# Gate loads moved into freed halves of the recurrent rows, with new timing for gate, residual and input-transpose work

A Trainium2 kernel in Tile, reviewed for correctness before it was run.

## The reference

~~~python
import math
import jax, jax.numpy as jnp
from jax import lax
import numpy as np
D_MODEL = 1024
BATCH = 1
SEQ = 1024
DEPTH = 1
DEC_BATCH = 8
DEC_SEQ = 4
PAST_LEN = 4096
PAGE_SIZE = 128
N_HEADS = 8
KV_HEADS = 2
GROUP = N_HEADS // KV_HEADS
HEAD_DIM = 64
Q_W = N_HEADS * HEAD_DIM
KV_W = KV_HEADS * HEAD_DIM
WINDOW = 128
REL_BUCKETS = 32
REL_MAX_DIST = 128
D_RNN = D_MODEL
RNN_BLOCKS = 16
RNN_BS = D_RNN // RNN_BLOCKS
CONV_W = 4
RG_C = 8.0
D_FF = 4 * D_MODEL
PLE_DIM = 256
EPS = 1e-6
NEG_INF = -1e30
IN_SIZES = (Q_W, KV_W, KV_W, D_RNN, D_RNN, D_MODEL, D_MODEL)
IN_COLS = sum(IN_SIZES)
IN_SPLITS = [int(s) for s in np.cumsum(IN_SIZES)[:-1]]
kernel_name = "hybrid_swa_sink_rglru_decode_step"
def rmsnorm(x, g):
    xf = x.astype(jnp.float32)
    y = xf * lax.rsqrt(jnp.mean(xf * xf, axis=-1, keepdims=True) + EPS) * g.astype(jnp.float32)
    return y.astype(x.dtype)
def rel_bucket(dist):
    n = jnp.maximum(dist, 0)
    max_exact = REL_BUCKETS // 2
    nf = jnp.maximum(n, 1).astype(jnp.float32)
    large = max_exact + (jnp.log(nf / max_exact) / math.log(REL_MAX_DIST / max_exact)
                         * (REL_BUCKETS - max_exact)).astype(jnp.int32)
    large = jnp.minimum(large, REL_BUCKETS - 1)
    return jnp.where(n < max_exact, n, large)
def window_attend(q, k, v, key_valid, sinks, rel_bias):
    B, N, Tq, H, Dh = q.shape
    Tk = k.shape[2]
    qg = q.reshape(B, N, Tq, KV_HEADS, GROUP, Dh)
    logits = jnp.einsum('bnqkgd,bnskd->bnkgqs', qg, k).astype(jnp.float32) * (Dh ** -0.5)
    dist = jnp.arange(Tq)[:, None] + (Tk - Tq) - jnp.arange(Tk)[None, :]
    bias = rel_bias[rel_bucket(dist)].astype(jnp.float32)
    bias = jnp.transpose(bias, (2, 0, 1)).reshape(KV_HEADS, GROUP, Tq, Tk)
    mask = (dist >= 0) & (dist <= WINDOW)
    mask = mask & key_valid[:, None, None, None, :]
    logits = jnp.where(mask, logits + bias, NEG_INF)
    sink = sinks.astype(jnp.float32).reshape(KV_HEADS, GROUP, 1, 1)
    m = jnp.maximum(jnp.max(logits, axis=-1, keepdims=True), sink)
    e = jnp.exp(logits - m)
    probs = e / (jnp.sum(e, axis=-1, keepdims=True) + jnp.exp(sink - m))
    out = jnp.einsum('bnkgqs,bnskd->bnqkgd', probs.astype(v.dtype), v)
    return out.reshape(B, N, Tq, H * Dh)
def causal_conv(x, prev, w, b):
    T = x.shape[1]
    xp = jnp.concatenate([prev.astype(x.dtype), x], axis=1)
    y = b + sum(w[j] * xp[:, j:j + T] for j in range(CONV_W))
    return y, xp[:, -(CONV_W - 1):]
def rglru(x, h0, wa, ba, wx, bx, lam):
    B, T, _ = x.shape
    xb = x.reshape(B, T, RNN_BLOCKS, RNN_BS)
    r = jax.nn.sigmoid((jnp.einsum('btnd,nde->btne', xb, wa).reshape(B, T, D_RNN) + ba).astype(jnp.float32))
    i = jax.nn.sigmoid((jnp.einsum('btnd,nde->btne', xb, wx).reshape(B, T, D_RNN) + bx).astype(jnp.float32))
    log_a = -RG_C * jax.nn.softplus(-lam.astype(jnp.float32)) * r
    a = jnp.exp(log_a)
    bterm = jnp.sqrt(-jnp.expm1(2.0 * log_a)) * (i * x.astype(jnp.float32))
    bterm = bterm.at[:, 0].add(a[:, 0] * h0.astype(jnp.float32))
    def combine(c1, c2):
        a1, b1 = c1
        a2, b2 = c2
        return a1 * a2, a2 * b1 + b2
    _, h = lax.associative_scan(combine, (a, bterm), axis=1)
    return h, h[:, -1]
def layer(x, p, k_past, v_past, conv_prev, h0, rel_bias, lw):
    B, T, _ = x.shape
    xn = rmsnorm(x, lw['norm1_g'])
    proj = xn @ lw['w_in']
    q, k, v, xr, gr, ga_logit, gr_logit = jnp.split(proj, IN_SPLITS, axis=-1)
    q = rmsnorm(q.reshape(B, T, N_HEADS, HEAD_DIM), lw['q_norm_g'])
    k = rmsnorm(k.reshape(B, T, KV_HEADS, HEAD_DIM), lw['k_norm_g'])
    v = v.reshape(B, T, KV_HEADS, HEAD_DIM)
    if k_past is None:
        nb = T // WINDOW
        qb = q.reshape(B, nb, WINDOW, N_HEADS, HEAD_DIM)
        kb = k.reshape(B, nb, WINDOW, KV_HEADS, HEAD_DIM)
        vb = v.reshape(B, nb, WINDOW, KV_HEADS, HEAD_DIM)
        kk = jnp.concatenate([jnp.concatenate([jnp.zeros_like(kb[:, :1]), kb[:, :-1]], axis=1), kb], axis=2)
        vv = jnp.concatenate([jnp.concatenate([jnp.zeros_like(vb[:, :1]), vb[:, :-1]], axis=1), vb], axis=2)
        key_valid = (jnp.arange(nb)[:, None] > 0) | (jnp.arange(2 * WINDOW)[None, :] >= WINDOW)
        att = window_attend(qb, kk, vv, key_valid, lw['sinks'], rel_bias).reshape(B, T, Q_W)
        k_all, v_all = k, v
        conv_prev = jnp.zeros((B, CONV_W - 1, D_RNN), x.dtype)
        h0 = jnp.zeros((B, D_RNN), jnp.float32)
    else:
        k_all = jnp.concatenate([k_past.astype(k.dtype), k], axis=1)
        v_all = jnp.concatenate([v_past.astype(v.dtype), v], axis=1)
        key_valid = jnp.ones((1, k_all.shape[1]), bool)
        att = window_attend(q[:, None], k_all[:, None], v_all[:, None], key_valid,
                            lw['sinks'], rel_bias)[:, 0]
    new_k = k_all[:, -WINDOW:]
    new_v = v_all[:, -WINDOW:]
    xc, new_conv = causal_conv(xr, conv_prev, lw['conv_w'], lw['conv_b'])
    h, h_last = rglru(xc, h0, lw['rg_wa'], lw['rg_ba'], lw['rg_wx'], lw['rg_bx'], lw['rg_lambda'])
    rnn = (h.astype(x.dtype) * jax.nn.gelu(gr)) @ lw['w_o_rnn']
    mix = (jax.nn.sigmoid(ga_logit) * (att @ lw['w_o_attn']) + jax.nn.sigmoid(gr_logit) * rnn) @ lw['w_out']
    x = x + mix
    hmid = jax.nn.relu(rmsnorm(x, lw['norm2_g']) @ lw['w_up'])
    x = x + (hmid * hmid) @ lw['w_down']
    gate = jax.nn.sigmoid(rmsnorm(x, lw['ple_norm_g']) @ lw['w_ple_gate'])
    x = x + gate * (p.astype(x.dtype) @ lw['w_ple'])
    return x, new_k, new_v, new_conv, h_last
def setup_inputs(seed: int = 0) -> dict:
    key = jax.random.key(seed)
    ks = jax.random.split(key, 32)
    f32 = jnp.float32
    def nrm(k, shape, scale=1.0):
        return jax.random.normal(k, shape, f32) * scale
    def gain(k, n):
        return 1.0 + 0.02 * jax.random.normal(k, (DEPTH, n), f32)
    u = jax.random.uniform(ks[20], (DEPTH, D_RNN), f32, minval=0.9, maxval=0.999)
    a0 = u ** (1.0 / RG_C)
    return {
        'x_prompt': nrm(ks[0], (BATCH, SEQ, D_MODEL)),
        'x_sample': nrm(ks[1], (DEC_BATCH, DEC_SEQ, D_MODEL)),
        'cache_k_win': nrm(ks[2], (DEPTH, DEC_BATCH, WINDOW, KV_HEADS, HEAD_DIM)),
        'cache_v_win': nrm(ks[3], (DEPTH, DEC_BATCH, WINDOW, KV_HEADS, HEAD_DIM)),
        'state_conv': nrm(ks[4], (DEPTH, DEC_BATCH, CONV_W - 1, D_RNN)),
        'state_h': nrm(ks[5], (DEPTH, DEC_BATCH, D_RNN), 0.5),
        'p_prompt': nrm(ks[6], (DEPTH, BATCH, SEQ, PLE_DIM)),
        'p_sample': nrm(ks[7], (DEPTH, DEC_BATCH, DEC_SEQ, PLE_DIM)),
        'rel_bias': nrm(ks[8], (REL_BUCKETS, N_HEADS), 0.2),
        'norm1_g': gain(ks[9], D_MODEL),
        'w_in': nrm(ks[10], (DEPTH, D_MODEL, IN_COLS), D_MODEL ** -0.5),
        'q_norm_g': gain(ks[11], HEAD_DIM),
        'k_norm_g': gain(ks[12], HEAD_DIM),
        'sinks': nrm(ks[13], (DEPTH, N_HEADS), 0.5),
        'w_o_attn': nrm(ks[14], (DEPTH, Q_W, D_MODEL), Q_W ** -0.5),
        'conv_w': nrm(ks[15], (DEPTH, CONV_W, D_RNN), CONV_W ** -0.5),
        'conv_b': nrm(ks[16], (DEPTH, D_RNN), 0.02),
        'rg_wa': nrm(ks[17], (DEPTH, RNN_BLOCKS, RNN_BS, RNN_BS), RNN_BS ** -0.5),
        'rg_ba': nrm(ks[18], (DEPTH, D_RNN), 0.02),
        'rg_wx': nrm(ks[19], (DEPTH, RNN_BLOCKS, RNN_BS, RNN_BS), RNN_BS ** -0.5),
        'rg_bx': nrm(ks[21], (DEPTH, D_RNN), 0.02),
        'rg_lambda': jnp.log(a0) - jnp.log1p(-a0),
        'w_o_rnn': nrm(ks[22], (DEPTH, D_RNN, D_MODEL), D_RNN ** -0.5),
        'w_out': nrm(ks[23], (DEPTH, D_MODEL, D_MODEL), D_MODEL ** -0.5),
        'norm2_g': gain(ks[24], D_MODEL),
        'w_up': nrm(ks[25], (DEPTH, D_MODEL, D_FF), D_MODEL ** -0.5),
        'w_down': nrm(ks[26], (DEPTH, D_FF, D_MODEL), D_FF ** -0.5),
        'ple_norm_g': gain(ks[27], D_MODEL),
        'w_ple_gate': nrm(ks[28], (DEPTH, D_MODEL, D_MODEL), D_MODEL ** -0.5),
        'w_ple': nrm(ks[29], (DEPTH, PLE_DIM, D_MODEL), PLE_DIM ** -0.5),
    }
def reference(x_prompt, x_sample, cache_k_win, cache_v_win, state_conv, state_h, p_prompt, p_sample,
              rel_bias, norm1_g, w_in, q_norm_g, k_norm_g, sinks, w_o_attn, conv_w, conv_b,
              rg_wa, rg_ba, rg_wx, rg_bx, rg_lambda, w_o_rnn, w_out, norm2_g, w_up, w_down,
              ple_norm_g, w_ple_gate, w_ple):
    xp, xs = x_prompt, x_sample
    kp_l, vp_l, cp_l, hp_l, ksl, vsl, csl, hsl = [], [], [], [], [], [], [], []
    for i in range(DEPTH):
        lw = dict(norm1_g=norm1_g[i], w_in=w_in[i], q_norm_g=q_norm_g[i], k_norm_g=k_norm_g[i],
                  sinks=sinks[i], w_o_attn=w_o_attn[i], conv_w=conv_w[i], conv_b=conv_b[i],
                  rg_wa=rg_wa[i], rg_ba=rg_ba[i], rg_wx=rg_wx[i], rg_bx=rg_bx[i],
                  rg_lambda=rg_lambda[i], w_o_rnn=w_o_rnn[i], w_out=w_out[i], norm2_g=norm2_g[i],
                  w_up=w_up[i], w_down=w_down[i], ple_norm_g=ple_norm_g[i],
                  w_ple_gate=w_ple_gate[i], w_ple=w_ple[i])
        xp, kp, vp, cp, hp = layer(xp, p_prompt[i], None, None, None, None, rel_bias, lw)
        xs, kss, vss, css, hss = layer(xs, p_sample[i], cache_k_win[i], cache_v_win[i],
                                       state_conv[i], state_h[i], rel_bias, lw)
        kp_l.append(kp); vp_l.append(vp); cp_l.append(cp); hp_l.append(hp)
        ksl.append(kss); vsl.append(vss); csl.append(css); hsl.append(hss)
    return (xp, xs,
            jnp.stack(kp_l), jnp.stack(vp_l), jnp.stack(cp_l), jnp.stack(hp_l),
            jnp.stack(ksl), jnp.stack(vsl), jnp.stack(csl), jnp.stack(hsl))
_drawn_inputs = setup_inputs
def setup_inputs(seed=0):
    import zlib
    import numpy as np
    out = dict(_drawn_inputs(seed))
    spreads = {}
    factors = {'rel_bias': 4.062,
     'norm1_g': 2.838,
     'q_norm_g': 8.0,
     'k_norm_g': 3.1,
     'sinks': 54.423,
     'rg_ba': 8.0,
     'rg_bx': 8.0,
     'norm2_g': 3.349,
     'ple_norm_g': 64.0}
    for name, (base, spread) in spreads.items():
        noise = np.random.default_rng([zlib.crc32(name.encode()), seed]).standard_normal(out[name].shape)
        drawn = base * np.exp(spread * noise) if base else spread * noise
        out[name] = __import__('jax').numpy.asarray(drawn.astype(out[name].dtype))
    for name, factor in factors.items():
        out[name] = (out[name] * factor).astype(out[name].dtype)
    return out
~~~

## The kernel before

This version deadlocked:

~~~text
DeadlockException: Deadlock detected!
Tile sig_6423 (needed by I-6424, InstDMACopy from kernel.py::897) is waiting for a slot of tag 'e4' of pool 'ev' (bufs=1); all of that tag's slots are held by gl_4466.
Tile acc_6786 (needed by I-6787, InstMatmult from kernel.py::1222) is waiting for a slot of tag 'acc' (without tag= or offset=, a tile's tag is its name) of pool 'acc' (bufs=4); all of that tag's slots are held by acc_6649, acc_6677, acc_6711, acc_6749.
If the tiles on a line above must be live at the same time, raise bufs= for their tag or give some of them another tag.
  line 1356, in kernel: with _tile.TileContext(nc) as tc:
~~~

Parts that the change does not touch are left out, as marked.

~~~python
import heapq
import math
from collections import deque
from contextlib import ExitStack
from itertools import chain
import numpy as np
import concourse.bass as bass
import concourse.tile as tile
from concourse import mybir
from concourse._compat import with_exitstack
F32 = mybir.dt.float32
F32R = mybir.dt.float32r
AF = mybir.ActivationFunctionType
ALU = mybir.AluOpType
P = 128
D = 1024
KT = D // P
NP = 1024
NB, NT = 8, 4
NS = NB * NT
T = NP + NS
CW = T // 3
CH = [(c * CW, CW) for c in range(3)]
TH, CQ = T // 2, T // 4
H, G, HD, WIN = 8, 2, 64, 128
QW, KVW = 512, 128
FF = 4096
PLE = 256
EPS = 1e-6
NEG = -1e30
UL = 384
OFF_K, OFF_V = QW, QW + KVW
OFF_XR = QW + 2 * KVW
OFF_GR, OFF_GA, OFF_GRL = OFF_XR + D, OFF_XR + 2 * D, OFF_XR + 3 * D
# ... lines 35 to 69 left out
def trunk(ctx: ExitStack, tc: tile.TileContext, I, O):
    nc = tc.nc
    PE, ACT, DVE, POOL, SP = nc.tensor, nc.scalar, nc.vector, nc.gpsimd, nc.sync
# ... lines 73 to 76 left out
    pool = lambda name, bufs=1, **kw: ctx.enter_context(tc.tile_pool(name=name, bufs=bufs, **kw))
# ... lines 78 to 81 left out
    first_ab, first_e, first_c, early = (tc.tile_pool(name=n, bufs=1, side=s) for n, s in
# ... lines 83 to 86 left out
    class big:
        @staticmethod
        def tile(shape, dtype, tag, name):
            return homes[tag[0]].tile(shape, dtype, tag=tag, name=name)
    spill = pool("spill", space=bass.MemoryType.DRAM)
    single = ExitStack()
    pm = single.enter_context(tc.tile_pool(name="pm", bufs=4, space=bass.MemoryType.PSUM))
    po = single.enter_context(tc.tile_pool(name="po", bufs=4, space=bass.MemoryType.PSUM))
    def main_bank():
        return pm.tile([P, 512], F32, tag="m", name="m")
    def bank():
        return po.tile([P, 512], F32, tag="o", name="o")
# ... lines 99 to 102 left out
    def fetch():
        if coming:
            load, split = coming.popleft()
            raws.append((load(), split))
    def divide():
        if raws:
            raw, split = raws.popleft()
            ready.append(split(raw))
            fetch()
    def weights():
        divide()
        return ready.popleft()
    def split_w(raw, nk, low=DVE, high=ACT.copy):
        hi = wpool.tile([P, KT, P], F32R, tag="wh", name="wh")
        lo = wpool.tile([P, KT, P], F32R, tag="wl", name="wl")
# ... lines 118 to 120 left out
    def raw_tile():
        return wpool.tile([P, KT, P], F32, tag="wraw", name="wraw")
    def use_w(w, c0, nk=KT, r0=0, low=DVE, high=ACT.copy):
        def load():
            raw = raw_tile()
            SP.dma_start(raw[:, :nk, :], w[r0:r0 + nk * P, c0:c0 + P].rearrange("(k p) c -> p k c", p=P))
            return raw
        coming.append((load, lambda raw: split_w(raw, nk, low, high)))
    def use_w_q(w, j):
        def load():
# ... lines 131 to 134 left out
            return raw
        coming.append((load, lambda raw: split_w(raw, KT)))
    def use_w_att(w, c0):
        def load():
# ... lines 139 to 142 left out
            return raw
        coming.append((load, lambda raw: split_w(raw, 4)))
    def use_w_rg(j):
        def load():
# ... lines 147 to 153 left out
        def split(wr):
            rg = big.tile([P, 4, P], F32R, tag="d5", name="rg")
            ACT.copy(rg[:, 0:2, :], wr)
            POOL.tensor_tensor(rg[:, 2:4, :], wr, f32(rg[:, 0:2, :]), op=ALU.subtract)
            return rg[:, 0:2, :], rg[:, 2:4, :]
        coming.append((load, split))
    w_in = I["w_in"][0]
    GA_ORDER = (5, 0, 6, 4, 1, 2, 3, 7)
# ... lines 162 to 202 left out
    ident = const.tile([P, P], F32, name="ident")
    blk = const1.tile([P, P], F32R, name="blk")
# ... lines 205 to 207 left out
    xa = big.tile([P, KT, T], F32R, tag="a", name="xa")
    xb = big.tile([P, KT, T], F32R, tag="b", name="xb")
    g1 = big.tile([P, T], F32, tag="e5", name="g1")
# ... lines 211 to 214 left out
    cx = [big.tile([P, 4, T], F32, tag=f"c{i}", name=f"cx{i}") for i in range(2)]
    xin = [cx[1][:, t, :D] for t in range(4)]
    xin += [big.tile([P, T], F32, tag=f"e{t}", name="xt")[:, :D] for t in range(3)]
# ... lines 218 to 224 left out
    sums, root, tmp = (const1.tile([P, 9], F32, name=n) for n in ("sums", "root", "tmp"))
# ... lines 226 to 260 left out
    hg = const.tile([P, 2], F32, name="hg")
    qg, kg = hg[:, 0:1], hg[:, 1:2]
    sink = const.tile([P, H], F32, name="sink")
    vec = const.tile([P, 80], F32, name="vec")
    vec_at = {"g2": 0, "g3": 8, "cw": 16, "cb": 48, "ba": 56, "bx": 64, "lam": 72}
    def load_vectors():
        SP.dma_start(sink, I["sinks"][0].partition_broadcast(P))
        SP.dma_start(smask, I["c_smask"])
        vrow = const1.tile([P, P], F32, name="vrow")
        for key, name in (("g2", "norm2_g"), ("g3", "ple_norm_g"), ("cw", "conv_w"), ("cb", "conv_b"),
# ... lines 271 to 273 left out
            SP.dma_start(vrow[vec_at[key]:vec_at[key] + src.shape[0], :], src)
        yield 4
        ps = bank()
        PE.transpose(ps[:, :80], vrow[:80, :], ident[:80, :80])
        DVE.tensor_copy(vec, ps[:, :80])
    qh = big.tile([P, 4, T], F32R, tag="c0", name="qh")
    ql = big.tile([P, 4, T], F32R, tag="c1", name="ql")
    kh = [big.tile([P, T], F32R, tag=f"d{g}", name=f"kh{g}") for g in range(G)]
    kl = [big.tile([P, T], F32R, tag=f"d{2 + g}", name=f"kl{g}") for g in range(G)]
    knew = const1.tile([P, NS], F32, name="knew")
    qnew = const1.tile([P, 4, NS], F32, name="qnew")
    vnew = const1.tile([NS, P], F32, name="vnew")
    def project_normalised(tag, gain, dest):
        raw = big.tile([P, T], F32, tag=tag, name="raw")
        def epilogue(c, t0, n, ps):
            i = project_normalised.count
            project_normalised.count += 1
            f = big.tile([P, 3, CW], F32, tag=("d6", "d7", "e4", "e5")[i % 2 if i < 4 else (i - 2) % 4], name="hn")
            parts = big.tile([P, 2, CW], F32R, tag=SQUARE_TAGS[i], name="parts")
# ... lines 293 to 298 left out
            def rest():
# ... lines 300 to 304 left out
                ACT.activation(r, r, AF.Exp, scale=-0.5)
                yield 1
                newton(r, ms, sq)
                DVE.scalar_tensor_tensor(x, x, gain, r, op0=ALU.mult, op1=ALU.mult)
                yield 1
                dest(c, t0, n, x)
            flow.run(rest(), 3 if 3 <= i < 10 else 2)
        return epilogue
    project_normalised.count = 0
    SQUARE_TAGS = ("e3", "e7", "e3", "e2", "e0", "e1", "e3", "e0", "e1", "e6", "e0", "e1", "e7", "e2", "e7")
# ... lines 315 to 327 left out
    def window_out(last, new, which):
# ... lines 329 to 331 left out
        w = const1.tile([P, 2, P], F32, tag="win", name="win", bufs=2)
# ... lines 333 to 340 left out
    s_dram = spill.tile([KT, P, T], F32, name="s_dram")
    def gate_r(j):
        st = stream.tile([P, T], F32, tag="st", name="sgr")
        linear(xnk, KT,
               lambda c, t0, n, ps: ACT.copy(st[:, t0:t0 + n], ps))
        SP.dma_start(s_dram[j], st)
    def put_q(j):
        def put(c, t0, n, qn):
# ... lines 349 to 356 left out
    relb = const1.tile([64, H], F32, name="relb")
    POOL.memset(relb, 0.0)
    POOL.memset(relb[32:33, :], NEG)
    sel = stream.tile([64, UL], F32, tag="st", name="sel")
    by_dist = const1.tile([H, UL], F32, tag="sb", name="by_dist")
    rev = spill.tile([H, P * UL], F32, name="rev")
    NK = WIN + NS
    smask = const1.tile([P, NS], F32, name="smask")
    sk = const1.tile([P, G], F32, name="sk")
# ... lines 366 to 373 left out
    def biases():
        for g in range(G):
            b = big.tile([P, 4, 2 * WIN], F32, tag=f"e{g}", name=f"bias{g}")
            SP.dma_start(b, rev[4 * g:4 * g + 4, WIN - 1:WIN - 1 + P * (UL - 1)]
                         .rearrange("h (q u) -> q h u", u=UL - 1)[:, :, :2 * WIN])
            bias.append(b)
        few = stream.tile([NT * 4, G, WIN + NT + 1], F32, tag="st", name="few")
        for t in range(NT):
# ... lines 382 to 384 left out
        each = stream.tile([NT * 4, NB, NT * 4], F32, tag="st", name="each")
        POOL.tensor_copy(each, ident[:NT * 4, :NT * 4].unsqueeze(1).to_broadcast([NT * 4, NB, NT * 4]))
        yield 2
        nonlocal sb
        sb = const1.tile([P, G, NK], F32, tag="sb", name="sb")
# ... lines 390 to 397 left out
    vt = stream.tile([P, T], F32, tag="st", name="vt")
# ... lines 399 to 416 left out
    held = []
    hold = lambda *a: held.append(a)
    def release(put):
        put(*held.pop(0))
# ... lines 421 to 471 left out
    vs = [big.tile([P, 8, P], F32R, tag=f"d{4 + g}", name="vs") for g in range(G)]
    def turn_v():
        for h in range(2):
# ... lines 475 to 478 left out
            for g in range(G):
# ... lines 480 to 482 left out
                DVE.tensor_tensor(v[:, :, other], pv[:, :, o], f32(v[:, :, o]), op=ALU.subtract)
            yield 1
        window_out(vt[:, NP - WIN:NP], vt[:, NP:], "v")
    flow.run(turn_v(), 1)
# ... lines 487 to 490 left out
    def attend():
        def logits(g, b):
# ... lines 493 to 496 left out
            m, nm, den, es = (const1.tile([P, 4], F32, tag=f"{n}{g}", name=n, bufs=2) for n in ("mx", "nm", "den", "es"))
            S = big.tile([P, 4, 2 * WIN], F32, tag=f"e{2 + g}", name="S")
# ... lines 499 to 519 left out
        def turn(g, b, S):
            ph = big.tile([P, 2, 512], F32R, tag=f"e{4 + 2 * g}", name="ph")
            pl = big.tile([P, 2, 512], F32R, tag=f"e{5 + 2 * g}", name="pl")
# ... lines 523 to 544 left out
        sums = big.tile([P, 4 * WIN], F32, tag="d7", name="sums")
        S = [None] * G
        for g in range(G):
            S[g] = logits(g, 0)
            yield 1
        for b in range(8):
            parts = [None] * G
            for g in range(G):
# ... lines 553 to 555 left out
                if b < 7:
                    S[g] = logits(g, b + 1)
                yield 1
            for g in range(G):
                values(g, b, parts[g])
            if b < 7:
                yield 1
        keep(7)
    def attend_samples():
        ck = big.tile([P, NB, P], F32, tag="e7", name="ck")
        cv = big.tile([P, NB, P], F32, tag="e6", name="cv")
        SP.dma_start(ck, I["cache_k_win"][0].rearrange("s w g d -> w s (g d)"))
        SP.dma_start(cv, I["cache_v_win"][0].rearrange("s w g d -> w s (g d)"))
        e4 = big.tile([P, T], F32, tag="e4", name="e4")
        S = e4[:, :G * NK].rearrange("p (g k) -> p g k", g=G)
# ... lines 571 to 574 left out
        for g in range(G):
            go = slice(g * HD, (g + 1) * HD)
            z = big.tile([P, D], F32, tag=f"e{2 + g}", name="qz")
# ... lines 578 to 582 left out
            for s in range(NB):
                POOL.tensor_copy(z[go, s * step:s * step + NT * 4].rearrange("p (t j) -> p t j", t=NT), src[:, s])
            qz.append(z)
        yield 2
        kt = big.tile([P, NB, P], F32, tag="e5", name="kt")
        for h in range(2):
# ... lines 589 to 591 left out
            ACT.copy(kt[:, 4 * h:4 * h + 4, :], ps.rearrange("p (s w) -> p s w", s=4))
        yield 1
        m, nm, den, es = (const1.tile([P, G], F32, tag="s" + n, name=n) for n in ("mx", "nm", "den", "es"))
        for g in range(G):
# ... lines 596 to 607 left out
            DVE.tensor_scalar(S[:, g, :], S[:, g, :], den[:, c], None, op0=ALU.mult)
            yield 1 + g
        ps = bank()
        for g in range(G):
# ... lines 612 to 614 left out
        DVE.tensor_copy(ptn[:NS], ps[:NS, 2 * P:].rearrange("p (g k) -> p g k", g=G))
        yield 1
        ps = bank()
        PE.matmul(ps[:, :2 * P], vnew, ptn[:NS], start=True, stop=True)
        pv = ps[:, 2 * P:].rearrange("p (g k) -> p g k", g=G)
        for s in range(NB):
            if s == NB // 2:
                yield 1
            PE.matmul(pv[:, :, s * 16:(s + 1) * 16], cv[:, s, :], pt[:, :, s * 16:(s + 1) * 16], start=True, stop=True)
        yield 1
        for g in range(G):
            go = slice(g * HD, (g + 1) * HD)
# ... lines 627 to 639 left out
    lt = const1.tile([P, 5, KT], F32, name="lt")
    la, ls, lz, lz2, lp = (lt[:, i, :] for i in range(5))
    nc8, nc16, pc8 = (const1.tile([P, KT], F32, name=n) for n in ("nc8", "nc16", "pc8"))
    def decay():
        DVE.tensor_scalar(la, lam, -1.0, None, op0=ALU.mult)
        DVE.tensor_tensor(ls, la, lam, op=ALU.max)
        ACT.activation(ls, ls, AF.Sigmoid, scale=-1.0)
        POOL.tensor_scalar(lz, ls, -1.0, 2.0, op0=ALU.mult, op1=ALU.add)
        yield 1
        DVE.reciprocal(lz, lz)
        POOL.tensor_tensor(lz, lz, ls, op=ALU.mult)
        POOL.tensor_tensor(lz2, lz, lz, op=ALU.mult)
        POOL.tensor_scalar(lp, lz2, 1.0 / 17, 1.0 / 15, op0=ALU.mult, op1=ALU.add)
        for d in (13, 11, 9, 7, 5, 3, 1):
            POOL.tensor_tensor(lp, lp, lz2, op=ALU.mult)
            POOL.tensor_scalar(lp, lp, 1.0 / d, None, op0=ALU.add)
            if d in (11, 5):
                yield 1
        POOL.tensor_tensor(lp, lp, lz, op=ALU.mult)
        DVE.tensor_scalar(la, la, 0.0, 8.0, op0=ALU.max, op1=ALU.mult)
# ... lines 660 to 664 left out
    srow = stream.tile([P, T], F32, tag="st", name="srow")
    SP.dma_start(srow[:24, :D], I["state_conv"][0].rearrange("s w d -> (s w) d"))
    SP.dma_start(srow[24:32, :D], I["state_h"][0])
    state = const1.tile([P, KT, 36], F32, name="state")
# ... lines 669 to 675 left out
    for j in range(KT):
        gate_r(j)
    rnn, open_gates = [], {}
    a_dram = spill.tile([KT, P, T], F32, name="a_dram")
    def recur(j):
        xr = big.tile([P, T], F32, tag="d6", name="xr")
        xsp = const1.tile([P, NB, 7], F32, tag="xsp", name="xsp", bufs=2)
# ... lines 683 to 691 left out
        xc = big.tile([P, T], F32, tag="d0", name="xc")
# ... lines 693 to 701 left out
        gl = big.tile([P, T], F32, tag=f"e{j}", name="gl")
        def gates():
            divide()
            rg = ready.popleft()
            xhl = [big.tile([P, T], F32R, tag=f"d{1 + 2 * b}", name="xhl") for b in range(2)]
            for b, low in enumerate((POOL, DVE)):
                o, other = halves(b)
                ACT.copy(xhl[b][o], xc[o])
                low.tensor_tensor(xhl[b][other], xc[o], f32(xhl[b][o]), op=ALU.subtract)
            yield 3
            wh, wl = rg
            rt = big.tile([P, T], F32, tag="d2", name="rt")
            it = big.tile([P, T], F32, tag="d4", name="it")
            for c, (t0, n) in enumerate(CH):
                t = slice(t0, t0 + n)
                for b in range(2):
# ... lines 718 to 720 left out
                    PE.matmul(ps, wl[:, b, :], xhl[b][:, t], start=False, stop=True)
                    ACT.activation(rt[o, t], ps[o], AF.Sigmoid, bias=col("ba", j)[o])
                    ACT.activation(it[o, t], ps[other], AF.Sigmoid, bias=col("bx", j)[o])
                if c == 1:
                    yield 1
            a = big.tile([P, T], F32, tag="d7", name="a")
            a2 = big.tile([P, T], F32, tag="d1", name="a2")
# ... lines 728 to 730 left out
            POOL.tensor_tensor(it, it, xc, op=ALU.mult)
            yield 1
            DVE.scalar_tensor_tensor(rt, a2, 1.0, rt, op0=ALU.add, op1=ALU.mult)
            yield 1
            ACT.activation(rt, rt, AF.Sqrt)
            DVE.tensor_tensor(rt, rt, it, op=ALU.mult)
            a0 = a[:, NP:].rearrange("p (s t) -> p s t", t=NT)[:, :, 0]
            b0 = rt[:, NP:].rearrange("p (s t) -> p s t", t=NT)[:, :, 0]
            ah = const1.tile([P, NB], F32, tag="ah", name="ah")
# ... lines 740 to 742 left out
            DVE.tensor_tensor_scan(a, a, rt, 0.0, op0=ALU.mult, op1=ALU.add)
            yield 1
            POOL.tensor_copy(state[:, j, 35:36], a[:, NP - 1:NP])
            POOL.tensor_copy(state[:, j, 24:32], a[:, NP:].rearrange("p (s t) -> p s t", t=NT)[:, :, NT - 1])
            POOL.tensor_tensor(gl, a, gl, op=ALU.mult)
            rnn.append(gl)
        flow.run(gates(), 1)
        linear(xnk, KT,
               lambda c, t0, n, ps: ACT.activation(gl[:, t0:t0 + n], ps, AF.Gelu_apprx_tanh))
        st = stream.tile([P, T], F32, tag="st", name="sga")
# ... lines 753 to 756 left out
        else:
            linear(xnk, KT,
                   lambda c, t0, n, ps: ACT.activation(st[:, t0:t0 + n], ps, AF.Sigmoid))
            open_gates[GA_ORDER[KT - 1 - j]] = st
    x_dram = spill.tile([KT, P, T], F32, name="x_dram")
    def turn_x():
        def load(j):
            xi = big.tile([P, T], F32, tag="e7", name="xi")[:, :D].rearrange("p (t d) -> p t d", t=8)
            xj = const.tile([NS, P], F32, tag="xj", name="xj")
            SP.dma_start(xi, xp[:, j * P:(j + 1) * P].rearrange("(t p) d -> p t d", p=P))
            SP.dma_start(xj, xs[:, j * P:(j + 1) * P])
            return xi, xj
        xi, xj = load(0)
        yield 3
        for j in range(KT):
            xo = big.tile([P, T], F32, tag="e6", name="xo")
            for h in range(2):
                ps = bank()
                for t in range(4):
                    PE.transpose(ps[:, t * P:(t + 1) * P], xi[:, 4 * h + t, :], ident)
                ACT.copy(xo[:, h * 512:(h + 1) * 512], ps)
                if h == 0:
                    yield 1
            ps = bank()
            PE.transpose(ps[:, :NS], xj, ident[:NS, :NS])
            ACT.copy(xo[:, NP:], ps[:, :NS])
            if j + 1 < KT:
                xi, xj = load(j + 1)
            yield 1
            SP.dma_start(x_dram[j], xo)
            yield 2
    for j in range(KT):
        if j == 2:
            flow.run(turn_x(), 1)
        recur(j)
    first_ab.__exit__(None, None, None)
    left = ctx.enter_context(tc.tile_pool(name="left", bufs=1, side="left", reuse_waits="tile"))
    A = [None] * KT
    def load_gate_a(j):
        A[j] = big.tile([P, T], F32, tag=f"d{j}", name="A")
        if j not in open_gates:
            SP.dma_start(A[j], a_dram[j])
    def open_gate_a(j):
        if j not in open_gates:
            ACT.activation(A[j], A[j], AF.Sigmoid)
            open_gates[j] = A[j]
    def last_rows():
        crow = stream.tile([P, T], F32, tag="st", name="crow")
        for h in range(2):
            ps = bank()
            for j in range(4):
                PE.transpose(ps[:36, j * P:(j + 1) * P], state[:, 4 * h + j, :], ident)
            DVE.tensor_copy(crow[:36, h * 512:(h + 1) * 512], ps[:36, :])
        SP.dma_start(O["conv_prompt"][0, 0], crow[32:35, :D])
        SP.dma_start(O["conv_sample"][0].rearrange("s w d -> (s w) d"), crow[0:24, :D])
        SP.dma_start(O["h_prompt"][0], crow[35:36, :D])
        SP.dma_start(O["h_sample"][0], crow[24:32, :D])
    pp, psm = I["p_prompt"][0, 0], I["p_sample"][0].rearrange("b t d -> (b t) d")
    ph, pl = (left.tile([P, 2, T], F32R, tag=f"ring{i}", name="pe") for i in range(2))
    wple = [left.tile([P, 2, D], F32R, tag=f"ring{2 + i}", name="wple") for i in range(2)]
    HALF = [slice(0, TH), slice(TH, T)]
    phases = [("rnn", 0), ("out", 0)] + [(kind, f) for f in range(FF // D) for kind in ("up", "down")]
    FIRST_UP = 2
    place, blocks = {}, {}
    def block_source(ph_, name):
        kind, f = phases[ph_]
        mh_, kh_ = int(name[1]) - 1, int(name[2]) - 1
        w, r0, c0 = {"rnn": (I["w_o_rnn"][0], 0, 0), "out": (I["w_out"][0], 0, 0),
                     "up": (I["w_up"][0], 0, f * D), "down": (I["w_down"][0], f * D, 0)}[kind]
        src = w[r0 + kh_ * 512:r0 + kh_ * 512 + 512, c0 + mh_ * 512:c0 + mh_ * 512 + 512]
        return src.rearrange("(k p) c -> p k c", p=P)
    def load_block(ph_, name):
        i = {"A12": 0, "A11": 1, "A21": 2, "A22": 3}[name]
        if ph_:
            i = place[ph_ - 1, {"A12": "A21", "A11": "A22", "A21": "A11", "A22": "A12"}[name]]
        t = left.tile([P, 4, 512], F32, tag=f"w{i}", name="wblock")
        place[ph_, name], blocks[ph_, name] = i, t
        src = block_source(ph_, name)
        for h in range(2):
            SP.dma_start(t[:, 2 * h:2 * h + 2, :], src[:, 2 * h:2 * h + 2, :])
    def embedding():
        praw = left.tile([P, 8, PLE], F32, tag="w2", name="praw")
        prow = left.tile([P, PLE], F32, tag="w1", name="prow")[:NS]
        wraw = left.tile([P, 2, D], F32, tag="w3", name="wpleraw")
# ... lines 841 to 843 left out
        load_block(0, "A12")
        yield 4
        def split(ks, o, ps):
            ACT.copy(ph[:, ks, o], ps)
# ... lines 848 to 852 left out
        load_block(0, "A11")
        yield 1
        for h in range(2):
            for k in range(2):
# ... lines 857 to 859 left out
                split(k, slice(h * 512, (h + 1) * 512), ps)
                yield 1
        load_block(0, "A21")
        for k in range(2):
            ACT.copy(wple[0][:, k, :], wraw[:, k])
            DVE.tensor_tensor(wple[1][:, k, :], wraw[:, k], f32(wple[0][:, k, :]), op=ALU.subtract)
            yield 1
        load_block(0, "A22")
    e_dram = spill.tile([KT, P, T], F32, name="e_dram")
    def embed(j):
        e = stream.tile([P, T], F32, tag="st", name="e")
        for c in range(4):
            o = slice(c * CQ, (c + 1) * CQ)
            ps = main_bank()[:, :CQ]
            product(ps, lambda k: tuple(w[:, k, j * P:(j + 1) * P] for w in wple), lambda k: (ph[:, k, o], pl[:, k, o]), 2)
            ACT.copy(e[:, o], ps)
            flow.step()
        SP.dma_start(e_dram[j], e)
    def attention_tile(i):
        j = GA_ORDER[i]
        if i + 2 < KT:
            load_gate_a(GA_ORDER[i + 2])
        linear(lambda k: (qh[:, k, :], ql[:, k, :]), 4,
               lambda c, t0, n, ps: DVE.tensor_tensor(A[j][:, t0:t0 + n], open_gates[j][:, t0:t0 + n], ps, op=ALU.mult))
        if i + 1 < KT:
            open_gate_a(GA_ORDER[i + 1])
    load_gate_a(GA_ORDER[0])
    load_gate_a(GA_ORDER[1])
    flow.run(embedding(), 2)
    for i in range(6):
        attention_tile(i)
    last_rows()
    for j in range(KT):
        embed(j)
    sigma_of, big_sigma = {}, []
    for j in range(4, KT):
        sig = big.tile([P, T], F32, tag=f"e{j}", name="sig")
        SP.dma_start(sig, s_dram[j])
        big_sigma.append(sig)
        sigma_of |= {(j, th_): sig[:, HALF[th_]] for th_ in range(2)}
    ring = [left.tile([P, 2, 2, TH], F32R, tag=f"ring{i}", name=f"ring{i}") for i in range(4)]
    s2 = [stream.tile([P, 4, 2 * P], F32, tag="st", name="s2") for _ in range(2)]
    xc_dram = spill.tile([28, P, 2, TH], F32, name="xc_dram")
    X, xn, shared = [None] * KT, [[None, None] for _ in range(4)], {}
    PRODUCTS = [("A12", "B21"), ("A11", "B11"), ("S2", "T2"), ("S3", "T3"), ("A22", "T4"), ("S1", "T1"), ("S4", "B22")]
    W_HOME = {"A12": "A12", "A11": "A11", "S3": "A21", "A22": "A22", "S1": "A11"}
    B_HOME = {"B21": (1, 0), "B11": (0, 0), "T2": (0, 0), "T3": (0, 1), "T4": (1, 0), "T1": (0, 0), "B22": (1, 1)}
    NPH = len(phases)
    STEPS = 28 * NPH
    def kept_place(j2, th_):
        return f"d{(2, 3, 0, 1)[j2] if th_ == 0 else (5, 7, 4, 6)[j2]}"
    def w_view(ph_, name, p2):
        if name in ("S2", "S4"):
            return s2[p2]
        return blocks[ph_, W_HOME.get(name, name)][:, :, 2 * p2 * P:2 * (p2 + 1) * P]
    def b_view(ph_, k2, kh_, th_):
        kind, f = phases[ph_]
        if kind == "rnn":
            return [rnn[4 * kh_ + 2 * k2 + i][:, HALF[th_]] for i in range(2)]
        return [(xn if kind == "up" else hid)[k2 + 2 * kh_][th_]]
    units = {}
    def later_up(ph_):
        kind, f = phases[ph_]
        return kind == "up" and f > 0
    def down_sums(s):
        ph_, at = divmod(s + 8, 28)
        if not 0 <= ph_ < NPH or later_up(ph_):
# ... lines 927 to 966 left out
    def w_high(u):
        ph_, q, p2 = u // 28, u % 28 // 4, u % 4 // 2
        tag = ("wraw", "wh", "wl")[u // 2 % 3]
        units[u] = [wpool.tile([P, 4, 2 * P], F32R, tag=tag, name=n) for n in ("wuh", "wul")]
# ... lines 971 to 1014 left out
    def x2_parts(j, th_):
        m, p2 = j // 4, j % 4 // 2
        if (m, p2, th_) not in x2:
            row, half = {(0, 0): (p2, 1), (1, 0): (2 + p2, 0), (1, 1): (p2, 0), (0, 1): (2 + p2, 1)}[m, th_]
            x2[m, p2, th_] = (hidden_rows(row, half, F32R, "x2h"),
                              big.tile([P, 2, TH], F32R, tag=kept_place(2 * m + p2, th_), name="x2l"))
        return tuple(t[:, j % 2] for t in x2[m, p2, th_])
    summed = set()
    def squares(j, th_, eng):
        x, o = X[j][:, HALF[th_]], HALF[th_]
        if th_ in summed:
            s = chunk_tmp("t")
# ... lines 1027 to 1031 left out
    def third_high(j, th_):
        squares(j, th_, POOL)
        x = X[j][:, HALF[th_]]
        ACT.activation(x2_parts(j, th_)[0], x, AF.Identity, scale=col("g3", j))
    def third_low(j, th_):
        hi, lo = x2_parts(j, th_)
        DVE.scalar_tensor_tensor(lo, X[j][:, HALF[th_]], col("g3", j), f32(hi), op0=ALU.mult, op1=ALU.subtract)
    def third_gain(j, th_):
        third_high(j, th_)
        third_low(j, th_)
    def evacuate(u, ps):
        ph_, q, p = u // 28, u % 28 // 4, u % 4
        kind, f = phases[ph_]
        def quarter(m, th_):
            r = p + 4 * m
            t = hid[r // 2][th_][:, r % 2] if kind in ("up", "rnn") else X[r][:, HALF[th_]]
            return t.rearrange("p (c n) -> p c n", c=2)
        q11, q12, q21, q22 = (quarter(m, th_) for m in range(2) for th_ in range(2))
        put = lambda to, of, op: DVE.tensor_tensor(to, of, ps, op=op)
        if kind in ("rnn", "up"):
            sign = 1.0 if later_up(ph_) else -1.0
            add, neg = ALU.add, ALU.add if later_up(ph_) else ALU.subtract
# ... lines 1054 to 1060 left out
            th_ = int(q > 4)
            if kind == "rnn":
                mix(p + 4 * (q in (4, 5)), th_)
                return
            h, r = (q12, q11, q21, q22)[(6, 1, 4, 5).index(q)], ssq[:, HALF[th_]].rearrange("p (c n) -> p c n", c=2)
            def squared_relu():
                DVE.scalar_tensor_tensor(h, h, 0.0, r, op0=ALU.max, op1=ALU.mult)
# ... lines 1068 to 1070 left out
        if kind == "out":
            if q == 1:
                shared[p] = big.tile([P, TH], F32, tag=f"d{4 + p}", name="shared")
# ... lines 1074 to 1077 left out
            for r, th_ in {2: ((p, 1),), 3: ((p + 4, 0), (p + 4, 1))}.get(q, ()):
                POOL.dma_start(X[r][:, HALF[th_]], shared[p], accum_op=ALU.add)
            if q in (1, 4, 5, 6):
                j, th_ = p + 4 * (q in (4, 5)), int(q > 4)
# ... lines 1082 to 1094 left out
    def differences(p):
        x12, x21, x22 = X[p][:, HALF[1]], X[p + 4][:, HALF[0]], X[p + 4][:, HALF[1]]
        for x in (x12, x21):
            DVE.tensor_tensor(x, x, x22, op=ALU.subtract)
    B_AT = {0: 0, 1: 1}
    SUMS_AT = {3: 0, 0: 1}
    gw, raw_gate = {}, {}
    def load_gate(j):
        if j < 4:
            raw = big.tile([P, 2, TH], F32, tag=kept_place(j, 1), name="graw").rearrange("p h n -> p (h n)")
            raw_gate[j] = raw[:, :D].rearrange("p (k c) -> p k c", k=KT)
        else:
            raw_gate[j] = wpool.tile([P, KT, P], F32, tag="wl", name="graw")
        SP.dma_start(raw_gate[j], I["w_ple_gate"][0, :, j * P:(j + 1) * P].rearrange("(k p) c -> p k c", p=P))
    def split_gate(j):
        if j < 4:
            i = place[NPH - 1, ("A21", "A22", "A11", "A12")[j]]
            w = left.tile([P, 2, KT, P], F32R, tag=f"w{i}", name="gw")
        else:
            w = left.tile([P, 2, KT, P], F32R, tag=f"ring{j - 4}", name="gw")
        gw[j] = w
        ACT.copy(w[:, 0], raw_gate[j])
        DVE.tensor_tensor(w[:, 1], raw_gate[j], f32(w[:, 0]), op=ALU.subtract)
    def prepare(s):
        if s % 2 == 0:
            if 0 <= s + 6 < STEPS:
                w_sums(s + 6)
            if 0 <= s + 4 < STEPS:
                w_high(s + 4)
        elif 0 <= s + 3 < STEPS:
            w_low(s + 3)
    def prepare_b(s):
        g, p = s // 4 + 1, s % 4
        if p in B_AT and 0 <= g < 7 * NPH:
            b_split(g, B_AT[p])
        if p in SUMS_AT:
            gg = g + 1 if p == 3 else g
            if 0 <= gg < 7 * NPH:
                b_sums(gg, SUMS_AT[p])
    def load_sigma(j, th_):
        sigma_of[j, th_] = sigmas[j]
        SP.dma_start(sigmas[j], s_dram[j, :, HALF[th_]])
    def sigmoid(t):
        ACT.activation(t, t, AF.Sigmoid)
    def mix(j, th_):
        th_ = int(th_)
        u, a = hid[j // 2][th_][:, j % 2], A[j][:, HALF[th_]]
        DVE.tensor_tensor(u, u, sigma_of[j, th_], op=ALU.mult)
        if j < 4 and th_ == 1:
            DVE.tensor_tensor(u, u, a, op=ALU.add)
        else:
            POOL.dma_start(u, a, accum_op=ALU.add)
    def load_residual(j):
        X[j] = big.tile([P, T], F32, tag=f"e{j}", name="X")
        SP.dma_start(X[j], x_dram[j])
    def mean_square(th_):
        o = HALF[th_]
        a = acc.tile([P, 2, 512], F32, tag="acc", name="acc")
        for c in range(2):
            oc = slice(o.start + c * CQ, o.start + (c + 1) * CQ)
            PE.matmul(a[:, c, :CQ], ones, ssq[:, oc], start=True, stop=True)
        DVE.tensor_scalar(ssq[:, o].rearrange("p (c n) -> p c n", c=2), a[:, :, :CQ], 1.0 / D, EPS, op0=ALU.mult, op1=ALU.add)
        ACT.preload_act_table_set("natural_log_exp_and_others")
    def second_norm(th_):
        mean_square(th_)
        rsqrt(hid[2 + th_][0][:, 0], ssq[:, HALF[th_]], hid[2 + th_][0][:, 1], ssq[:, HALF[th_]])
    def scaled_row(j, th_):
        if xn[j // 2][th_] is None:
            xn[j // 2][th_] = big.tile([P, 2, TH], F32, tag=kept_place(j // 2, th_), name="xn")
        ACT.activation(xn[j // 2][th_][:, j % 2], X[j][:, HALF[th_]], AF.Identity, scale=col("g2", j))
    def hidden_rows(j2, th_, dtype, name):
        return lower.tile([P, 2, TH], dtype, tag=f"h{j2}{th_}", name=name)
    hooks = {}
    def hook(s, fn, *args):
        hooks.setdefault(s, []).append(lambda: fn(*args))
    for j in range(4):
        hook(2 + j, lambda j=j: sigmoid(sigma_of[j, 0]))
        hook(6 + 2 * j, load_residual, j)
        hook(8 + 2 * j, lambda j=j: sigmoid(big_sigma[j]))
        hook(10 + j, load_sigma, j, 1)
        hook(18 + j, lambda j=j: sigmoid(sigma_of[j, 1]))
        hook(24 + j, load_residual, j + 4)
        hook(84 + j, differences, j)
    hook(28 + 23, second_norm, 0)
    hook(28 + 30, summed.clear)
    hook(56 + 2, second_norm, 1)
    def begin(s):
        prepare(s)
        down_sums(s)
        prepare_b(s)
    down_sums(-8)
    for s in (-6, -5, -4):
        flow.later(s + 7, lambda s=s: begin(s))
    flow.later(4, lambda: begin(-3))
    for i in (6, 7):
        attention_tile(i)
    flow.finish()
    single.close()
    early.__exit__(None, None, None)
    first_c.__exit__(None, None, None)
    acc = ctx.enter_context(tc.tile_pool(name="acc", bufs=4, space=bass.MemoryType.PSUM, reuse_waits="tile"))
    lower = ctx.enter_context(tc.tile_pool(name="lower", bufs=1, side="right", reuse_waits="tile"))
    late = ctx.enter_context(tc.tile_pool(name="late", bufs=1, side="right", reuse_waits="tile"))
    ones = late.tile([P, P], F32, name="ones")
    POOL.memset(ones, 1.0)
    ssq2 = ssq = late.tile([P, T], F32, name="ssq")
    temps = deque(late.tile([P, TH], F32, name=f"t{i}") for i in range(2))
    sigmas = [*temps, *(ssq[:, o] for o in HALF)]
    hid = [[hidden_rows(j2, h, F32, "hid") for h in range(2)] for j2 in range(4)]
    for j in range(4):
        load_sigma(j, 0)
    begin(-2)
    begin(-1)
    pending = deque()
    for s in range(STEPS):
        ph_, q, p = s // 28, s % 28 // 4, s % 4
        if p == 0 and q >= 3 and ph_ + 1 < NPH:
            load_block(ph_ + 1, {3: "A12", 4: "A11", 5: "A21", 6: "A22"}[q])
        prepare(s)
        down_sums(s)
        a = acc.tile([P, 2, 512], F32, tag="acc", name="acc")
        wh, wl = units[s // 2 * 2]
        m = slice(s % 2 * P, (s % 2 + 1) * P)
        for c in range(2):
            ps = a[:, c, :CQ]
            for k in range(4):
                r = ring[2 * (s // 4 % 2) + k // 2][:, k % 2, :, c * CQ:(c + 1) * CQ]
                PE.matmul(ps, wh[:, k, m], r[:, 0, :], start=k == 0, stop=False)
                PE.matmul(ps, wh[:, k, m], r[:, 1, :], start=False, stop=False)
                PE.matmul(ps, wl[:, k, m], r[:, 0, :], start=False, stop=k == 3)
        while pending:
            evacuate(*pending.popleft())
        pending.append((s, a[:, :, :CQ]))
        for work in hooks.pop(s, ()):
            work()
        prepare_b(s)
        left_over = STEPS - s
        if left_over in (26, 25, 24, 23):
# ... lines 1233 to 1241 left out
    def load_e():
        if embed_order:
            j, h = embed_order.popleft()
            e = wpool.tile([P, TH], F32, tag="wraw", name="e")
            SP.dma_start(e, e_dram[j, :, HALF[h]])
            embedded.append(e)
    load_e()
    load_e()
# ... lines 1250 to 1253 left out
    def third_norm(th_):
        o = HALF[th_]
        a = acc.tile([P, 2, 512], F32, tag="acc", name="acc")
        for c in range(2):
# ... lines 1258 to 1261 left out
        rms[th_] = wpool.tile([P, TH], F32, tag="wh", name="rms3")
        rsqrt(rms[th_], ssq2[:, o], chunk_tmp("t"))
    def write_out(j, parts):
        for tt in parts:
            yo = wpool.tile([P, len(tt), P], F32, tag="wl", name="yo")
            ps = acc.tile([P, 2, 512], F32, tag="acc", name="acc")[:, 0, :]
# ... lines 1268 to 1273 left out
    def gate_out(j, th_, gt, e, a, cs):
        o = slice(HALF[th_].start + cs[0] * CQ, HALF[th_].start + (cs[-1] + 1) * CQ)
        og = slice(cs[0] * CQ, (cs[-1] + 1) * CQ)
        n = len(cs)
        v = lambda t: t.rearrange("p (c n) -> p c n", c=n)
        DVE.tensor_tensor(v(gt[:, og]), a[:, cs[0]:cs[-1] + 1, :CQ], v(rms[th_][:, og]), op=ALU.mult)
        ACT.activation(gt[:, og], gt[:, og], AF.Sigmoid, scale=-0.5)
        DVE.tensor_tensor(gt[:, og], gt[:, og], e[:, og], op=ALU.mult)
        DVE.tensor_tensor(X[j][:, o], X[j][:, o], gt[:, og], op=ALU.add)
    lows = []
    rest = deque((4, 5, 6, 7, 0, 1, 2, 3))
    def second_half(n):
        for _ in range(n):
            j = rest.popleft()
            third_high(j, 1)
            lows.append((j, 1))
    for th_ in range(2):
        for j in range(KT):
# ... lines 1292 to 1296 left out
            gt = stream.tile([P, TH], F32, tag="st", name="gt")
            a = acc.tile([P, 2, 512], F32, tag="acc", name="acc")
# ... lines 1299 to 1316 left out
            if th_ == 0:
                if j == 0:
                    for i in range(4):
                        x12, x22 = X[i][:, HALF[1]], X[i + 4][:, HALF[1]]
                        DVE.tensor_tensor(x12, x12, x22, op=ALU.add)
                if j < 2:
# ... lines 1323 to 1330 left out
_INS = ["x_prompt", "x_sample", "cache_k_win", "cache_v_win", "state_conv", "state_h", "p_prompt", "p_sample",
# ... lines 1332 to 1334 left out
_OUTS = [("y_prompt", (1, 1024, 1024)), ("y_sample", (8, 4, 1024)),
# ... lines 1336 to 1339 left out
def kernel(**inputs):
# ... lines 1341 to 1350 left out
    for name, a in given.items():
        arrays[f"in_{name}"] = a
        I[name] = nc.dram_tensor(f"in_{name}", a.shape, mybir.dt.from_np(a.dtype), kind="ExternalInput").ap()
    for name, shape in _OUTS:
        O[name] = nc.dram_tensor(f"out_{name}", shape, F32, kind="ExternalOutput").ap()
# ... lines 1356 to 1360 left out
~~~

## The change

The recurrent gates `s_dram` no longer need `e4`–`e7` while the recurrent rows still occupy those tags. Each half-row of gates is loaded into a half of an `rnn` tile whose Strassen operand has already been split, or into one of the four `sigmas` places. It is passed through the sigmoid a few steps later and consumed by `mix`. The residual rows `X[j]` follow once the `rnn` tile of the same tag is finished, and `turn_x`, which stages the residual in DRAM, is spread over more steps.

~~~diff
--- before.py
+++ after.py
@@ -781,11 +781,11 @@
             PE.transpose(ps[:, :NS], xj, ident[:NS, :NS])
             ACT.copy(xo[:, NP:], ps[:, :NS])
             if j + 1 < KT:
                 xi, xj = load(j + 1)
-            yield 1
+            yield 2
             SP.dma_start(x_dram[j], xo)
-            yield 2
+            yield 3
     for j in range(KT):
         if j == 2:
             flow.run(turn_x(), 1)
         recur(j)
@@ -890,14 +890,8 @@
         attention_tile(i)
     last_rows()
     for j in range(KT):
         embed(j)
-    sigma_of, big_sigma = {}, []
-    for j in range(4, KT):
-        sig = big.tile([P, T], F32, tag=f"e{j}", name="sig")
-        SP.dma_start(sig, s_dram[j])
-        big_sigma.append(sig)
-        sigma_of |= {(j, th_): sig[:, HALF[th_]] for th_ in range(2)}
     ring = [left.tile([P, 2, 2, TH], F32R, tag=f"ring{i}", name=f"ring{i}") for i in range(4)]
     s2 = [stream.tile([P, 4, 2 * P], F32, tag="st", name="s2") for _ in range(2)]
     xc_dram = spill.tile([28, P, 2, TH], F32, name="xc_dram")
     X, xn, shared = [None] * KT, [[None, None] for _ in range(4)], {}
@@ -1130,13 +1124,14 @@
         if p in SUMS_AT:
             gg = g + 1 if p == 3 else g
             if 0 <= gg < 7 * NPH:
                 b_sums(gg, SUMS_AT[p])
-    def load_sigma(j, th_):
-        sigma_of[j, th_] = sigmas[j]
-        SP.dma_start(sigmas[j], s_dram[j, :, HALF[th_]])
-    def sigmoid(t):
-        ACT.activation(t, t, AF.Sigmoid)
+    sigma_of = {}
+    def load_sigma(j, th_, place):
+        sigma_of[j, th_] = place
+        SP.dma_start(place, s_dram[j, :, HALF[th_]])
+    def sigmoid(j, th_):
+        ACT.activation(sigma_of[j, th_], sigma_of[j, th_], AF.Sigmoid)
     def mix(j, th_):
         th_ = int(th_)
         u, a = hid[j // 2][th_][:, j % 2], A[j][:, HALF[th_]]
         DVE.tensor_tensor(u, u, sigma_of[j, th_], op=ALU.mult)
@@ -1167,14 +1162,17 @@
     hooks = {}
     def hook(s, fn, *args):
         hooks.setdefault(s, []).append(lambda: fn(*args))
     for j in range(4):
-        hook(2 + j, lambda j=j: sigmoid(sigma_of[j, 0]))
-        hook(6 + 2 * j, load_residual, j)
-        hook(8 + 2 * j, lambda j=j: sigmoid(big_sigma[j]))
-        hook(10 + j, load_sigma, j, 1)
-        hook(18 + j, lambda j=j: sigmoid(sigma_of[j, 1]))
-        hook(24 + j, load_residual, j + 4)
+        hook(2 + j, sigmoid, j, 0)
+        hook(10 + j, load_sigma, j + 4, 0, rnn[j][:, HALF[1]])
+        hook(12 + j, lambda j=j: load_sigma(j + 4, 1, sigmas[j]))
+        hook(14 + j, sigmoid, j + 4, 0)
+        hook(15 + j, load_sigma, j, 1, rnn[j + 4][:, HALF[0]])
+        hook(18 + j, sigmoid, j + 4, 1)
+        hook(21 + j, load_residual, j)
+        hook(22 + j, sigmoid, j, 1)
+        hook(26 + j, load_residual, j + 4)
         hook(84 + j, differences, j)
     hook(28 + 23, second_norm, 0)
     hook(28 + 30, summed.clear)
     hook(56 + 2, second_norm, 1)
@@ -1201,9 +1199,9 @@
     temps = deque(late.tile([P, TH], F32, name=f"t{i}") for i in range(2))
     sigmas = [*temps, *(ssq[:, o] for o in HALF)]
     hid = [[hidden_rows(j2, h, F32, "hid") for h in range(2)] for j2 in range(4)]
     for j in range(4):
-        load_sigma(j, 0)
+        load_sigma(j, 0, sigmas[j])
     begin(-2)
     begin(-1)
     pending = deque()
     for s in range(STEPS):
~~~

## The check

The check is the build for the chip, then a run in the instruction-level simulator with its race detector on. The run must end, and the outputs must be finite and agree with the reference within bounds. The ways it can end:

A. it passes
B. a data race: two accesses to the same memory (SBUF, PSUM or DRAM) that nothing orders, a PSUM bank conflict among them
C. a semaphore race: a wait that different increments can meet, or an increment or clear that is not ordered with a wait and can change what the wait sees
D. deadlock or hang: instructions wait on each other for ever, whether the build finds the cycle, the simulator stops, or the run times out
E. NaN or inf turns up in an output or on the way
F. wrong values: finite, but they differ from the reference by more than the check allows
G. a read of memory that was never written or still holds another tile's data, or an access out of bounds
H. the build refuses the kernel: no space, an operand or instruction that the hardware rules do not allow, or a check of the builder such as low-precision accumulation
I. the chip stops the program with an error

## The review, before the run

**Reuse of the `rnn` halves.** `b_split(g, k2)` is issued at `s = 4(g-1)+k2`.
- T3 lives in (0,1), which is `rnn[0..3][:, HALF[1]]`, and is last split at s=8 and 9. `hook(10 + j, load_sigma, j + 4, 0, ...)` comes after that.
- T4 lives in (1,0), which is `rnn[4..7][:, HALF[0]]`, and is split at 12 and 13. The load there is at 15+j.
- T1 in (0,0) is split at 16 and 17, and B22 in (1,1) at 20 and 21.
- `b_sums` is hidden. With these homes T4 needs T2 and B21, and T1 can be B22−T2, so neither needs the (0,1) half again.

All of these are ordinary write-after-read edges in code order.

**Gates against `mix`.** `evacuate` runs one step after its product.
- `mix(j,0)` falls at 5+j, with its sigmoid at 2+j.
- `mix(j+4,0)` falls at 17+j, with load 10+j and sigmoid 14+j.
- `mix(j+4,1)` falls at 21+j, with load 12+j into `sigmas[j]` (free since 5+j) and sigmoid 18+j.
- `mix(j,1)` falls at 25+j, with load 15+j and sigmoid 22+j.

Every row is loaded, activated and used in that order. Each slice is `[P, TH]`.

**Residual tiles.** `load_residual(j)` at 21+j follows the last use of `rnn[j]`, at 17+j or earlier. `load_residual(j+4)` at 26+j follows `mix(j,1)` at 25+j and the B22 split. The first use of `X[p]` is at 29+p. The `e` tags therefore form no cycle inside the main loop.

**Python binding.** `rnn[j]` is sliced when hooks are registered, after all eight appends. `sigmas` is not defined there yet, but the lambda defers it. The `place` parameter shadows the outer dictionary only locally. `ssq` and the two `temps` hold gates only until step 24, before squares begin.

**Pacing of `turn_x`, the place that deserves least trust.** `xo` takes tag `e6` and `xi` takes `e7`, with one slot each. `recur(6)` and `recur(7)` claim the same tags for `gl` and keep them into the rnn phase. Every `xo` must therefore be first written before `gl` of `recur(6)`.

`linear` is hidden, but `embed` steps once per chunk. The shortest reuse distances in `SQUARE_TAGS` also equal the 2- and 3-step delays at one step per chunk. Eight `gate_r` calls then give 24 steps, matching the three steps per block in `attend`. Each `recur` has three linears, so 9 steps.

`turn_x` starts at the first step of `recur(2)`. The first `gl` write of `recur(6)` comes after 4·9+3 = 39 steps.
- Old period 1+1+2 = 4: iteration j starts at 4+4j, so j=7 starts at 32, which fits.
- New period 1+2+3 = 6: iteration j starts at 4+6j, so j=6 starts at 40 and j=7 at 46. Both come after `gl` has taken `e6`.

The last `xo` would then wait for `rnn[6]`, which is released only well into the rnn phase. Its transposes hold `o` banks meanwhile: three for one iteration, with the next iteration taking the fourth. `last_rows` and the later transposes need those banks, and `acc` needs all eight PSUM banks. The ring operands depend on `embedding`, so `rnn[6]` cannot be released and the cycle closes. The `e7` side fits: the last `xi` is first written at 41, before `gl` of `recur(7)` at about 48.

This fails to be a fault only if a recurrence takes about 11 or more steps, for example through an extra step per `linear`. No visible line provides that.

**Numerics and races.** The arithmetic is unchanged; gates and operands are the same values in other places. The new DMAs touch tracked tiles, so a race is unlikely. The earlier report also showed `acc` slots not draining, and visible lines do not fully explain that, so another cycle may remain.

Chances: A 27%, B 2%, C 1%, D 62%, E 1%, F 3%, G 2%, H 2%, I 0%.

Forecast: D

## The result

The version deadlocked.

~~~text
DeadlockException: Deadlock detected!
Tile wraw_5199 (needed by I-5200, InstDMACopy from kernel.py::126) is waiting for a slot of tag 'wraw' (without tag= or offset=, a tile's tag is its name) of pool 'weights' (bufs=2); all of that tag's slots are held by wraw_5053, wraw_5160.
Tile xo_5188 (needed by I-5194, InstTensorCopy from kernel.py::777) is waiting for a slot of tag 'e6' of pool 'ev' (bufs=1); all of that tag's slots are held by gl_5156.
If the tiles on a line above must be live at the same time, raise bufs= for their tag or give some of them another tag.
  line 1354, in kernel: with _tile.TileContext(nc) as tc:
~~~

## The repair

A later version passed the same check. Against the failing version:

~~~diff
--- before.py
+++ after.py
@@ -776,23 +776,23 @@
                     PE.transpose(ps[:, t * P:(t + 1) * P], xi[:, 4 * h + t, :], ident)
                 ACT.copy(xo[:, h * 512:(h + 1) * 512], ps)
                 if h == 0:
                     yield 1
             ps = bank()
             PE.transpose(ps[:, :NS], xj, ident[:NS, :NS])
             ACT.copy(xo[:, NP:], ps[:, :NS])
             if j + 1 < KT:
                 xi, xj = load(j + 1)
-            yield 2
+            yield 1
             SP.dma_start(x_dram[j], xo)
             yield 3
     for j in range(KT):
-        if j == 2:
+        if j == 1:
             flow.run(turn_x(), 1)
         recur(j)
     first_ab.__exit__(None, None, None)
     left = ctx.enter_context(tc.tile_pool(name="left", bufs=1, side="left", reuse_waits="tile"))
     A = [None] * KT
     def load_gate_a(j):
         A[j] = big.tile([P, T], F32, tag=f"d{j}", name="A")
         if j not in open_gates:
             SP.dma_start(A[j], a_dram[j])
~~~

## Which parts matter

Each of these was run through the same check:

- only the part of the repair at lines 785 to 785 (from `yield 2`) of the failing version: deadlocked ("DeadlockException: Deadlock detected! / Tile gl_5184 (needed by I-5215, InstActivation from kernel.py::751) is waiting for a slot of tag 'e6' of pool 'ev' (bufs=1); all of that tag's slots are held by xo_5166. / Tile wraw_5229 (needed by I-5230, InstDMACopy from kernel.py::126) is waiting for a slot of tag 'wraw' (without tag= or offset=, a tile's tag is its name) of pool 'weights' (bufs=2); all of that tag's slots are held by wraw_5075, wraw_5188.")
- only the part of the repair at lines 789 to 789 (from `if j == 2:`) of the failing version: passed the check

## Why

**The fault.** The change lengthens each trip of `turn_x`. The pauses around `SP.dma_start(x_dram[j], xo)` go from `yield 1` and `yield 2` to `yield 2` and `yield 3`. The generator still starts at `if j == 2:`. Its output tile `xo` uses tag `e6` of a pool with one slot. The row `gl` of `recur(6)` uses the same tag through `tag=f"e{j}"`, and it stays live as `rnn[6]` into the rnn phase, which reads it and, after this change, also parks a gate half-row in it.

**Code order.** The tool names `xo_5188` as the waiter, at line 777, `ACT.copy(xo[:, h * 512:(h + 1) * 512], ps)`. The holder is `gl_5156`. Only `recur(6)` makes a `gl` with tag `e6`, so the holder is that row. It has the lower number and already has the slot, so in write order `gl` stands before this `xo`. The `xo` must then outwait `rnn[6]`.

**The count.** The review takes nine steps per recurrence.
- Started in `recur(2)`, the first `gl` write of `recur(6)` falls at 4·9+3 = 39.
- The old trip is 1+1+2 = 4 steps, so trip 7 starts at 4+28 = 32.
- The new trip is 1+2+3 = 6 steps, so trips 6 and 7 start at 40 and 46, both after 39.

The body of `linear` and the stepping code are left out. The count may be off by a step or two, and `xo_5188` is only probably trip 6.

**How the stall spreads.** While `xo` waits, its transposes hold banks. Each trip calls `bank()` three times, and `po` has four slots. In the same report, `wraw_5199` waits behind `wraw_5053` and `wraw_5160`, so the stream of weight tiles has stopped too. The report does not print the links between the two waits. Starved banks are a candidate, not a finding.

**The repair.** Starting at `if j == 1:` is enough by itself: that single line passed with the six-step trip kept. It gives the generator one more recurrence. By the same count the first `gl` write moves to 5·9+3 = 48, while trip 7 writes `xo` first at 46 and its remaining pieces at 47. This is a cure, because the last `xo` now comes before `gl` in the slot order and can drain.

Changing `yield 2` to `yield 1` alone still deadlocked, with the roles reversed. There `gl_5184` waits for `e6`, held by `xo_5166`. The lower-numbered `xo` has the slot and is earlier in write order, and `gl` waits for its release. The trip is then 1+1+3 = 5 steps, so trip 7 starts at 39, level with `gl`. On this count its second half (40) and its store (41) are traced after `gl`. It is therefore not enough for `xo` to be written first; it must also be able to finish. In the full repair the `yield 1` edit only adds slack.

The move of the gates into halves of `rnn` did not have to be undone. The passing version keeps it, and the earlier wait of `sig_6423` on `e4` is gone.

**Not settled.** The evidence does not show which dependency keeps `xo_5166` from draining, or which wait ties the `wraw` tiles to `e6`. In the passing single-line version the count puts the last store at 49, after `gl` at 48. So in that run a store alone after `gl` seems harmless, or the count is slightly off. Restoring the old four-step trip in the failing version: not run.

## On a chip

Nothing reaches a chip, because the slot cycle is found while the kernel is being built and no program results. If the same waits were issued as semaphores they could never be met; the Trainium skill's page "Debugging Trainium Hangs" lists an unsatisfiable set of waits among the causes of a hang. No chip run is shown.

## The review in hindsight

The review was right in letter and cause. The deciding step was "New period 1+2+3 = 6: iteration j starts at 4+6j, so j=6 starts at 40 and j=7 at 46. Both come after `gl` has taken `e6`." The tool named exactly that tag, waiter and holder.

One step needs an addition. "Every `xo` must therefore be first written before `gl` of `recur(6)`" is right as a necessary condition, but it is not sufficient. In the run with only line 785 repaired, `xo` had the slot first and the build still deadlocked. The body of `turn_x` shows why first write is not the whole deadline: `xo` gets its second half one yield after its first, and its store comes later still.

The forecast path through `embedding`, the ring operands and `acc` was not what the report printed. The report listed weight tiles at line 126 instead.

## What to carry to other kernels

When a background generator shares a one-slot tag with a long-lived tile, multiply the steps of one trip by the trips before the last, add the starting delay, and compare the last trip with the step at which the other tile is first written. Lengthening a pause inside the loop moves the start of the last trip by the added steps times the number of trips before it. Check that the last short-lived tile can be completed and released before the long-lived one is due, not only that it is written first. Here an earlier start was enough, while trimming one yield merely swapped waiter and holder.
